# A change to a kernel

A Trainium2 kernel in Tile for eight cores. Each change is traced through the code before it is run; then its result is given, and at the end why.

## The inputs

From the reference program:

~~~python
D_MODEL = 1024
BATCH = 1
SEQ = 256
DEPTH = 2
GRID_W = 64
CTX_LEN = 256
HEAD_DIM = 128
FNET_GROUPS = 4
FNET_GROUP_DIM = 64
FNET_WIDTH = FNET_GROUPS * FNET_GROUP_DIM
GQA_Q_HEADS = 6
GQA_KV_HEADS = 2
GQA_GROUP = GQA_Q_HEADS // GQA_KV_HEADS
AB_IN_WIDTH = FNET_WIDTH + (GQA_Q_HEADS + 2 * GQA_KV_HEADS) * HEAD_DIM
AB_OUT_WIDTH = FNET_WIDTH + GQA_Q_HEADS * HEAD_DIM
ROPE_THETA = 10000.0
Q_BLOCK = 128
NA_HEADS = 8
NA_WIDTH = NA_HEADS * HEAD_DIM
NA_KH = 8
NA_KW = 16
NA_ROWS_PER_BLOCK = Q_BLOCK // GRID_W
NEG_INF = -1e30
N_EXPERTS = 64
TOP_K = 8
EXPERT_DIM = 256
SHARED_DIM = 256
ROUTE_SCALE = 2.5
MOE_BLOCK = 128
DN_ALPHA = (2 * DEPTH) ** 0.25
DN_BETA = (8 * DEPTH) ** -0.25
N_EVEN = (DEPTH + 1) // 2
N_ODD = DEPTH // 2
LN_EPS = 1e-6
RMS_EPS = 1e-6
kernel_name = "hybrid_fourier_gqa_natten_moe_deepnorm"
_drawn_inputs = setup_float32
def setup_float32(seed: int = 0) -> dict:
    key = jax.random.key(0)
    ks = iter(jax.random.split(key, 32))
    D = D_MODEL
    def nrm(shape, scale):
        return jax.random.normal(next(ks), shape, jnp.float32) * scale
    return {
        "x": nrm((BATCH, SEQ, D), 1.0),
        "c": nrm((BATCH, D), 1.0),
        "ctx": nrm((BATCH, CTX_LEN, D), 1.0),
        "c_ctx": nrm((D,), 1.0),
        "w_mod": nrm((DEPTH, D, 6 * D), 0.5 * D ** -0.5),
        "b_mod": nrm((DEPTH, 6 * D), 0.02),
        "ln1_g": 1.0 + nrm((DEPTH, D), 0.05),
        "ln1_b": nrm((DEPTH, D), 0.02),
        "ln2_g": 1.0 + nrm((DEPTH, D), 0.05),
        "ln2_b": nrm((DEPTH, D), 0.02),
        "ab_w_in": nrm((N_EVEN, D, AB_IN_WIDTH), D ** -0.5),
        "ab_w_fnet": nrm((N_EVEN, FNET_GROUPS, FNET_GROUP_DIM, FNET_GROUP_DIM), FNET_GROUP_DIM ** -0.5),
        "ab_q_norm": 1.0 + nrm((N_EVEN, HEAD_DIM), 0.05),
        "ab_k_norm": 1.0 + nrm((N_EVEN, HEAD_DIM), 0.05),
        "ab_w_out": nrm((N_EVEN, AB_OUT_WIDTH, D), AB_OUT_WIDTH ** -0.5 * DN_BETA),
        "na_w_in": nrm((N_ODD, D, 3 * NA_WIDTH), D ** -0.5),
        "na_rpb": nrm((N_ODD, NA_HEADS, 2 * NA_KH - 1, 2 * NA_KW - 1), 0.5),
        "na_w_out": nrm((N_ODD, NA_WIDTH, D), NA_WIDTH ** -0.5 * DN_BETA),
        "moe_w_router": nrm((DEPTH, D, N_EXPERTS), D ** -0.5),
        "moe_bias": nrm((DEPTH, N_EXPERTS), 0.01),
        "moe_w_gate": nrm((DEPTH, N_EXPERTS, D, EXPERT_DIM), D ** -0.5),
        "moe_w_up": nrm((DEPTH, N_EXPERTS, D, EXPERT_DIM), D ** -0.5),
        "moe_w_down": nrm((DEPTH, N_EXPERTS, EXPERT_DIM, D), EXPERT_DIM ** -0.5 * DN_BETA),
        "sh_w_gate": nrm((DEPTH, D, SHARED_DIM), D ** -0.5),
        "sh_w_up": nrm((DEPTH, D, SHARED_DIM), D ** -0.5),
        "sh_w_down": nrm((DEPTH, SHARED_DIM, D), SHARED_DIM ** -0.5 * DN_BETA),
    }
def setup_float32(seed=0):
    import zlib
    import numpy as np
    out = dict(_drawn_inputs(seed))
    spreads = {}
    factors = {'ctx': 3.64, 'ab_q_norm': 8.0, 'ab_k_norm': 8.0, 'na_rpb': 8.0}
    for name, (base, spread) in spreads.items():
        noise = np.random.default_rng([zlib.crc32(name.encode()), seed]).standard_normal(out[name].shape)
        drawn = base * np.exp(spread * noise) if base else spread * noise
        out[name] = __import__('jax').numpy.asarray(drawn.astype(out[name].dtype))
    for name, factor in factors.items():
        out[name] = (out[name] * factor).astype(out[name].dtype)
    return out
def setup_inputs():
    return {k: jnp.asarray(v).astype(jnp.bfloat16) for k, v in setup_float32(0).items()}
~~~

## The kernel

This version passes the check below. Parts that the changes do not touch are left out, as marked.

~~~python
import numpy as np
import ml_dtypes
import concourse.bass as bass
import concourse.tile as tile
from concourse import mybir
F32 = mybir.dt.float32
BF = mybir.dt.bfloat16
I32 = mybir.dt.int32
U32 = mybir.dt.uint32
AF = mybir.ActivationFunctionType
OP = mybir.AluOpType
AX = mybir.AxisListType
RG = [list(range(8))]
CHUNK = 128
ALL8 = ("core_a", "core_b", "hbm")
ALPHA = float((2 * 2) ** 0.25)
SCALE = float(128 ** -0.5)
BF_NP = ml_dtypes.bfloat16
def input_shard_spec():
    return {
        "w_mod": (None, None, ALL8),
        "b_mod": (None, ALL8),
        "moe_w_gate": (None, ALL8, None, None),
        "moe_w_up": (None, ALL8, None, None),
        "moe_w_down": (None, ALL8, None, None),
        "na_rpb": (None, ALL8, None, None),
    }
# ... lines 28 to 68 left out
    slot = np.arange(1, 129, dtype=np.float32)
# ... lines 70 to 85 left out
def kernel(tc, ins, outs):
# ... lines 87 to 90 left out
    with ExitStack() as st:
# ... lines 92 to 96 left out
        wk = phase.enter_context(tc.sbuf_pool(name="wkA", bufs=1))
        wk2 = phase.enter_context(tc.sbuf_pool(name="wkA2", bufs=2))
        psp = st.enter_context(tc.psum_pool(name="psp", bufs=6))
        psg = st.enter_context(tc.psum_pool(name="psg", bufs=1))
        def PS(name="ps"):
            return psp.tile([128, 512], F32, tag="ps", name=name)
        def PSB(name="psb"):
            return psp.tile([128, 1024], BF, tag="ps", name=name)
        def T(shape, dt, name, pool=con, **kw):
            return pool.tile(shape, dt, name=name, **kw)
        mult, add, sub = OP.mult, OP.add, OP.subtract
        V, S, G, P = nc.vector, nc.scalar, nc.gpsimd, nc.tensor
        pid = nc.sync.partition_id()
        pid = nc.sync.snap(pid)
        def after(dma, inst):
            tc.add_manual_dep(dma.ins, inst.ins.name,
                              mybir.DependencyInfo(mybir.DependencyClass.Sync, mybir.DependencyReason.DATA),
                              reason="load order")
        chain, gates, deep = [], [None], [2]
        def bulk(dst, src, gate=None):
            d = nc.sync.dma_start(dst, src)
            if gate is not None:
                gates[0] = gate
            if gates[0] is not None:
                after(d, gates[0])
            if len(chain) >= deep[0]:
                after(d, chain[-deep[0]])
            chain.append(d)
            return d
        vec = T([96, 128], BF, "vec")
        V.memset(vec[:], 0.0)
        ident = T([128, 128], BF, "ident")
# ... lines 129 to 132 left out
        GUB, DNB = 8, 8
        def gutile(shape, name):
            return wpool.tile(shape, BF, tag="gu", name=name, bufs=GUB)
# ... lines 136 to 157 left out
        zero = T([128, 1024], BF, "zero")
# ... lines 159 to 162 left out
        hdram = [nc.dram_tensor(f"hrows{l}", [8, 64 // (l + 1), 1024], BF) for l in range(2)]
        ydram = [[nc.dram_tensor(f"yrows{l}_{i}", [512 // (l + 1) + 128, 1024], BF) for i in range(2)] for l in range(2)]
        stk = [T([128, 64], BF, "stk0"), T([64, 32], BF, "stk1")]
# ... lines 166 to 174 left out
        shw = []
        nc.sync.dma_start(win[2][:, 0:4], wsrc[:, 0:4, 1024:1536])
        nc.sync.dma_start(win[2][:, 4:8], wsrc[:, 4:8, 1024:1536])
        def load_front(gate):
            nc.sync.dma_start(trig[:], tabs["trig"][bass.ds(pid * 128, 128), :].rearrange("p (c d) -> p c d", c=2))
            nc.sync.dma_start(perm[:], tabs["perm"][:, :])
            bulk(win[0][:], wsrc[:, :, 0:512], gate=gate)
            bulk(win[1][:], wsrc[:, :, 512:1024])
            nc.sync.dma_start(ft[:], tabs["ft"][bass.ds(pid * 64, 64), :].rearrange("p (c d) -> p c d", c=8))
            nc.sync.dma_start(bd[:], tabs["bd"][:, :].rearrange("p (c d) -> p c d", c=2))
            nc.sync.dma_start(wfn[:], ins["ab_w_fnet"][0].rearrange("(a g) c d -> (g c) a d", g=2))
# ... lines 186 to 204 left out
        def zero_rows(l, i, gate=None):
            for h in range(2 // (l + 1)):
                bulk(ydram[l][i][h * 256:(h + 1) * 256, :].rearrange("(a p) d -> p a d", p=128),
                     zero[:].unsqueeze(1).broadcast_to([128, 2, 1024]), gate=gate if h == 0 else None)
        def load_shared(l, gate=None):
            gu = gutile([128, 8, 2, 256], f"sgu{l}")
            bulk(gu[:, :, 0, :], ins["sh_w_gate"][l].rearrange("(k p) n -> p k n", p=128), gate=gate)
            bulk(gu[:, :, 1, :], ins["sh_w_up"][l].rearrange("(k p) n -> p k n", p=128))
            dn = wpool.tile([128, 2, 1024], BF, tag="dn", bufs=DNB, name=f"sdn{l}")
            bulk(dn[:], ins["sh_w_down"][l].rearrange("(k p) n -> p k n", p=128))
            shw.append((gu, dn))
        def load_gu(l, e, gate=None):
            gu = gutile([128, 8, 2, 256], f"gu{l}_{e}")
            bulk(gu[:, :, 0, :], ins["moe_w_gate"][l, e].rearrange("(k p) n -> p k n", p=128), gate=gate)
            bulk(gu[:, :, 1, :], ins["moe_w_up"][l, e].rearrange("(k p) n -> p k n", p=128))
            moe_w[l].append([gu, None])
        def load_dn(l, e):
            dn = wpool.tile([128, 2, 1024], BF, tag="dn", bufs=DNB, name=f"dn{l}_{e}")
            bulk(dn[:], ins["moe_w_down"][l, e].rearrange("(k p) n -> p k n", p=128))
            moe_w[l][e][1] = dn
        gtiles = [psg.tile([128, 512], F32, tag=f"g{i}", name=f"g{i}") for i in range(2)]
        ones = T([128, 128], BF, "ones")
# ... lines 227 to 238 left out
        warm = T([1, 1], BF, "warm")
# ... lines 240 to 246 left out
        def lnvec(i, l):
            o = 16 + 16 * i + 8 * l
            return vT[:, o:o + 8]
        xoT = T([128, 8, 64], F32, "xoT")
        def x_transpose():
            ps = PSB("xops")
            for k in range(8):
                P.transpose(ps[:, k * 64:(k + 1) * 64], xo[:, k * 128:(k + 1) * 128], ident[0:64, 0:64])
            V.tensor_copy(xoT[:], ps[:, 0:512].rearrange("p (k t) -> p k t", k=8))
# ... lines 256 to 270 left out
        def mod_vecs(l, al):
            mv = T([128, 6, 8, 2], F32, f"mv{l}")
            V.tensor_copy(mv[:].rearrange("p v k s -> p (v k) s"), al[:].rearrange("p r m s -> p (r m) s"))
            V.tensor_scalar(mv[:, 1], mv[:, 1], 1.0, None, add)
            return mv
        def folded(l, mv, vi, i, li, name):
            G_ = T([128, 8, 2], F32, f"G{name}")
            B_ = T([128, 8, 2], F32, f"B{name}")
            V.tensor_tensor(G_[:], mv[:, vi + 1], lnvec(i, li).unsqueeze(2).broadcast_to([128, 8, 2]), mult)
            V.tensor_tensor(B_[:], mv[:, vi + 1], lnvec(i + 1, li).unsqueeze(2).broadcast_to([128, 8, 2]), mult)
            V.tensor_tensor(B_[:], B_[:], mv[:, vi], add)
            return G_, B_
# ... lines 283 to 291 left out
        def modulate(dst, srct, mv, n_s, w):
            for s in range(n_s):
                sl = slice(s * w, (s + 1) * w)
                tmp = wrk.tile([128, 8, w], F32, tag="modtmp", name="modtmp")
                V.tensor_tensor(tmp[:], srct[:, :, sl], mv[:, 1, :, s:s + 1].broadcast_to([128, 8, w]), mult)
                V.tensor_tensor(dst[:, :, sl], tmp[:], mv[:, 0, :, s:s + 1].broadcast_to([128, 8, w]), add)
# ... lines 298 to 301 left out
        def project(ps, heads):
            for i, h in enumerate(heads):
                c0 = 256 + 128 * h
                j, o = c0 // 512, c0 % 512
                for k in range(8):
                    P.matmul(ps[:, i * 64:(i + 1) * 64], lhsT=win[j][:, k, o:o + 128], rhs=hoT[:, k, :],
                             start=(k == 0), stop=(k == 7))
        def rope(psv, nh, gain, name):
            g = T([128, 2, nh, 32], F32, f"{name}g", pool=wk)
            V.tensor_scalar(g[:].rearrange("p s h t -> p h s t"), psv.rearrange("p h (s t) -> p h s t", s=2),
                            gain, None, mult)
            rp = PS("rot")
            P.matmul(rp[:, 0:nh * 32], lhsT=perm[:], rhs=g[:, 0], start=True, stop=True)
            t1 = T([128, nh, 32], F32, f"{name}t1", pool=wk)
            V.tensor_tensor(t1[:], rp[:, 0:nh * 32].rearrange("p (h t) -> p h t", h=nh),
                            trig[:, 1:2, :].broadcast_to([128, nh, 32]), mult)
            V.tensor_tensor(g[:, 0], g[:, 0], trig[:, 0:1, :].broadcast_to([128, nh, 32]), mult)
            return g, t1
# ... lines 320 to 362 left out
        for i in range(4):
            P.matmul(psq[0:96, i:i + 1], lhsT=sqq[:, i // 2, 3 * (i % 2):3 * (i % 2) + 3, :].rearrange("p h t -> p (h t)"),
                     rhs=onec[:], start=True, stop=True)
        qg, qt1 = rope(pqv, 6, vT[:, 92:93], "q")
        qT = T([128, 2, 6, 32], BF, "qT", pool=wk)
        V.tensor_tensor(qT[:, 0], qg[:, 0], qt1[:], add)
        S.copy(qT[:, 1], qg[:, 1])
        rq = T([96, 4], F32, "rq", pool=wk)
        S.activation(rq[:], psq[0:96, 0:4], AF.Sqrt, bias=eps[0:96])
        S.activation(warm[:], rq[0:1, 0:1], AF.Exp)
        V.reciprocal(rq[:], rq[:])
        V.tensor_scalar(rq[:], rq[:], SCALE, None, mult)
# ... lines 375 to 383 left out
        for s in range(2):
            for g in range(2):
                i = 2 * s + g
                ps = PS("sc")
                n = 512 if s == 0 else 256
                kv = kall[:, :, g, :] if s == 0 else kall[:, :, g, 32:64]
                P.matmul(ps[0:96, 0:n], lhsT=qT[:, s, 3 * g:3 * g + 3, :].rearrange("p h t -> p (h t)"), rhs=kv,
                         start=True, stop=True)
                V.tensor_reduce(nmx[:, i:i + 1], ps[0:96, 0:n], axis=AX.X, op=OP.max)
                V.tensor_tensor(nmx[:, i:i + 1], nmx[:, i:i + 1], nrq[:, i:i + 1], mult)
                pb_ = T([96, 8, 64], BF, f"pb{g}", pool=wk) if s == 0 else pctx[g]
                dst = pb_[:] if s == 0 else pb_[:, :, 32:64]
                S.activation(dst, ps[0:96, 0:n].rearrange("p (r t) -> p r t", r=8), AF.Exp, bias=nmx[:, i:i + 1],
                             scale=rq[:, i:i + 1], accum_out=sums[:, i:i + 1])
                if i == 3:
                    S.activation(warm[:], sums[0:1, 3:4], AF.Sqrt)
                V.reciprocal(sums[:, i:i + 1], sums[:, i:i + 1])
                V.tensor_scalar(dst, dst, sums[:, i:i + 1], None, mult)
                pbs.append(pb_)
        for a in range(2):
            for q in range(2):
                ps = PS("fnps")
                P.matmul(ps[:, 0:64], lhsT=bd[:, q, :], rhs=wfn[:, a, :], start=True, stop=True)
                V.tensor_copy(mm[0:64, a, q, 0:64], ps[0:64, 0:64])
                S.copy(mm[64:128, a, q, 64:128], ps[64:128, 0:64])
        for cc_ in range(2):
            ps = PS("fc")
            for r in range(8):
                P.matmul(ps[:, 0:128], lhsT=vfa[:, r, 256 + cc_ * 128:256 + (cc_ + 1) * 128], rhs=ft[:, r, :],
                         start=(r == 0), stop=(r == 7))
            A = wk2.tile([128, 128], BF, tag="fA", name="fA")
            S.copy(A[:], ps[:, 0:128])
            p2 = PS("fd")
            P.matmul(p2[:, 0:64], lhsT=mm[:, cc_, 0, :], rhs=A[:, 0:64], start=True, stop=False)
            P.matmul(p2[:, 0:64], lhsT=mm[:, cc_, 1, :], rhs=A[:, 64:128], start=False, stop=True)
            S.copy(oT[:, cc_, :], p2[:, 0:64])
        ptss = []
        def p_trans(i):
            pt = PSB("pt")
            for r in range(8):
                P.transpose(pt[0:64, r * 96:(r + 1) * 96], pbs[i][:, r, :], ident[0:96, 0:96])
            pts = wk2.tile([64, 8, 96], BF, tag="pts", name="pts")
            V.tensor_copy(pts[:], pt[0:64, 0:768].rearrange("p (a q) -> p a q", a=8))
            ptss.append(pts)
        p_trans(0)
        for i in range(4):
            s, g = i // 2, i % 2
            if i < 3:
                p_trans(i + 1)
            po = PS("po")
            for r in range(8):
                P.matmul(po[:, 0:96], lhsT=vfa[:, r, g * 128:(g + 1) * 128], rhs=ptss[i][:, r, :],
                         start=(r == 0), stop=(r == 7))
            S.copy(oT[:, 2 + 3 * g:5 + 3 * g, s * 32:(s + 1) * 32], po[:, 0:96].rearrange("p (h t) -> p h t", h=3))
        def softmax_rows(sview, np_, n, scale, last):
            mx = wk2.tile([128, 1], F32, tag="mx", name="mx")[0:np_]
            V.tensor_reduce(mx[:], sview, axis=AX.X, op=OP.max)
            nm = wk2.tile([128, 1], F32, tag="nm", name="nm")[0:np_]
            V.tensor_scalar(nm[:], mx[:], -scale, None, mult)
            sm = wk2.tile([128, 1], F32, tag="sm", name="sm")[0:np_]
            pe = wk2.tile([128, n], F32, tag=f"pe{n}", name="pe")[0:np_]
            S.activation(pe[:], sview, AF.Exp, bias=nm[:], scale=scale, accum_out=sm[:])
            if last:
                S.activation(warm[:], sm[0:1, :], AF.Sqrt, scale=0.0)
            V.reciprocal(sm[:], sm[:])
            pb_ = wk2.tile([128, n], BF, tag=f"pb{n}", name="pbf")[0:np_]
            V.tensor_scalar(pb_[:], pe[:], sm[:], None, mult)
            return pb_
        def proj_out(w, oT_, nt):
            ps = PS("yps")
            pv = ps[:, 0:8 * nt].rearrange("p (k t) -> p k t", k=8)
            for dk in range(8):
                for c_ in range(8):
                    P.matmul(pv[:, dk, :], lhsT=w[:, c_, dk * 128:(dk + 1) * 128], rhs=oT_[:, c_, :],
                             start=(c_ == 0), stop=(c_ == 7))
            return pv
        def layernorm(yv, xres, mv, gi, nt, ns, nxt=None):
            w = nt // ns
            z = wrk.tile([128, 8, nt], F32, tag=f"z{nt}", name="z", bufs=1)
            for s in range(ns):
                sl = slice(s * w, (s + 1) * w)
                V.tensor_tensor(z[:, :, sl], yv[:, :, sl], mv[:, gi, :, s:s + 1].broadcast_to([128, 8, w]), mult)
            V.scalar_tensor_tensor(z[:], xres[:], ALPHA, z[:], mult, add)
            zz = wrk.tile([128, 8, 2, nt], BF, tag=f"zz{nt}", name="zz", bufs=1)
            S.activation(zz[:, :, 1, :], z[:], AF.Square)
            V.tensor_copy(zz[:, :, 0, :], z[:])
            ps = PS("lnps")
            for k in range(8):
                P.matmul(ps[:, 0:2 * nt], lhsT=ones[:], rhs=zz[:, k, :, :], start=(k == 0), stop=(k == 7))
            mean = wrk.tile([128, nt], F32, tag=f"mean{nt}", name="mean", bufs=1)
            V.tensor_copy(mean[:], ps[:, 0:nt])
            var = wrk.tile([128, nt], F32, tag=f"var{nt}", name="var", bufs=1)
            V.tensor_tensor(var[:], mean[:], mean[:], mult)
            V.scalar_tensor_tensor(var[:], ps[:, nt:2 * nt], 1e-6, var[:], add, sub)
            rstd = wrk.tile([128, nt], F32, tag=f"rstd{nt}", name="rstd", bufs=1)
            V.tensor_scalar(var[:], var[:], 1e-6, None, OP.max)
            S.activation(rstd[:], var[:], AF.Sqrt)
            if nxt is not None:
                S.activation(warm[:], rstd[0:1, 0:1], nxt)
            V.reciprocal(rstd[:], rstd[:])
            xn = wrk.tile([128, 8, nt], F32, tag=f"xn{nt}", name="xn", bufs=1)
            V.tensor_tensor(xn[:], z[:], mean[:].unsqueeze(1).broadcast_to([128, 8, nt]), sub)
            V.tensor_tensor(xn[:], xn[:], rstd[:].unsqueeze(1).broadcast_to([128, 8, nt]), mult)
            return xn
        def affine(dst, xn, g, b, nt, ns, eng=None):
            eng = eng or V
            w = nt // ns
            for s in range(ns):
                sl = slice(s * w, (s + 1) * w)
                tmp = wrk.tile([128, 8, w], F32, tag=f"aff{w}", name="aff", bufs=1)
                eng.tensor_tensor(tmp[:], xn[:, :, sl], g(s).broadcast_to([128, 8, w]), mult)
                eng.tensor_tensor(dst[:, :, sl], tmp[:], b(s).broadcast_to([128, 8, w]), add)
        def gather_tok(src, nt, name):
            al = T([128, 8, 8, nt], BF, name, pool=wk, tag="tok8")
            with tc.collective(replica_groups=RG, shared_outs=[al[:]], sems=1) as cc:
                (rv,) = cc.sems
                inc = cc.remote_dma_broadcast_einops(al[:], src[:], remote_sem=rv, repeat="R p k t -> S p R k t")
                cc.wait_inc(rv, inc, acquire=[al[:]])
            return al
        def moe(l, h2f, nt, more=None, tail_loads=None, done_hook=None, rs_hook=None):
            NT = 8 * nt
            NC = NT // 128
# ... lines 506 to 509 left out
            def shared():
                sgu = shw[l][0]
                pgs = PS("shg")
                for j in range(2):
                    for hc in range(2):
                        for k in range(8):
                            P.matmul(pgs[:, (2 * j + hc) * nt:(2 * j + hc + 1) * nt], lhsT=sgu[:, k, j, hc * 128:(hc + 1) * 128],
                                     rhs=h2[:, k, :], start=(k == 0), stop=(k == 7))
                ssl = T([128, 2 * nt], BF, f"ssl{l}", pool=wk)
                S.activation(ssl[:], pgs[:, 0:2 * nt], AF.Silu)
                sact = T([128, 2, nt], BF, f"sact{l}", pool=wk)
                V.tensor_tensor(sact[:].rearrange("p a t -> p (a t)"), ssl[:], pgs[:, 2 * nt:4 * nt], mult)
                return sact
            ps = PSB("htp")
            for k in range(8):
                P.transpose(ps[0:nt, k * 128:(k + 1) * 128], h2[:, k, :], ident[:])
            htok = T([nt, 1024], BF, f"htok{l}", pool=wk)
            S.copy(htok[:], ps[0:nt, :])
            hd = hdram[l]
            gall = T([8, 8, nt], BF, f"gall{l}")
            with tc.collective(replica_groups=RG, shared_outs=[hd[:, :, :], gall[:]], sems=2) as cc:
                inc0 = cc.remote_dma_broadcast_einops(hd[:, :, :], htok[:], remote_sem=cc.sems[0], repeat="R t d -> S R t d")
                ps = PS("rt")
                for j, hh in enumerate((h2, lo)):
                    for k in range(8):
                        P.matmul(ps[0:nt, 0:64], lhsT=hh[:, k, :], rhs=wr[l][:, k, :], start=(j == 0 and k == 0), stop=(j == 1 and k == 7))
                sc = T([nt, 64], F32, f"sc{l}")
                S.activation(sc[:], ps[0:nt, 0:64], AF.Tanh, scale=0.5)
                V.tensor_scalar(sc[:], sc[:], 0.5, 0.5, mult, add)
                se = T([nt, 64], F32, f"se{l}")
# ... lines 540 to 551 left out
                ps = PSB("gtp")
                P.transpose(ps[0:64, 0:nt], gt[:], ident[0:nt, 0:nt])
                gT = T([64, nt], BF, f"gT{l}")
                V.tensor_copy(gT[:], ps[0:64, 0:nt])
# ... lines 556 to 560 left out
            for c_ in range(NC):
                P.transpose(pg_[:, c_ * 8:(c_ + 1) * 8], gv[:, c_ * 128:(c_ + 1) * 128], ident[0:8, 0:8])
            pgv = pg_[:, 0:8 * NC].rearrange("p (a b) -> p a b", a=NC)
            mk = T([128, NC, 8], BF, f"mk{l}", pool=wk)
# ... lines 565 to 567 left out
            V.tensor_copy(rtab[:, 0:NC, :, 3], pgv)
            pp = PS("posT")
            for c_ in range(NC):
                for j in range(c_ + 1):
                    P.matmul(pp[:, c_ * 8:(c_ + 1) * 8], lhsT=(tri if j == c_ else one1)[:], rhs=mk[:, j, :],
                             start=(j == 0), stop=(j == c_))
            cps = PS("cnt")
            for c_ in range(NC):
                P.matmul(cps[:, 0:8], lhsT=one1[:], rhs=mk[:, c_, :], start=(c_ == 0), stop=(c_ == NC - 1))
# ... lines 577 to 579 left out
            def onehot(pos, behind=None):
                A = wk2.tile([128, NC, 128], BF, tag="oneh", name="oneh", bufs=3)
                for c_ in range(NC):
                    oi = V.tensor_scalar(A[:, c_, :], iota[:], pos(c_), None, OP.is_equal)
                    if behind:
                        tc.add_manual_dep(oi.ins, behind[1], NoS, reason="order")
                return A
            def slots(ohs, rhss, name, behind=None):
                n = len(ohs)
                pl = PS("pl")
                for j in range(n):
                    for c_ in range(NC):
                        pi = P.matmul(pl[:, 4 * j:4 * j + 4], lhsT=ohs[j][:, c_, :], rhs=rhss[j](c_), start=(c_ == 0), stop=(c_ == NC - 1))
                        if behind:
                            tc.add_manual_dep(pi.ins, behind[0], NoS, reason="order")
                lf = T([128, n, 4], F32, f"lf{name}", pool=wk)
                V.tensor_copy(lf[:].rearrange("p a b -> p (a b)"), pl[:, 0:4 * n])
                gi = T([128, n], U32, f"gi{name}", pool=wk)
                glist.append(V.tensor_tensor(gi[:], lf[:, :, 0], lf[:, :, 1], add))
                V.scalar_tensor_tensor(lf[:, :, 0], lf[:, :, 2], base[:, 2 * l + 1:2 * l + 2], lf[:, :, 0], mult, add)
                si = T([128, n], U32, f"si{name}", pool=wk)
                V.scalar_tensor_tensor(si[:], lf[:, :, 0], base[:, 2 * l:2 * l + 1], lf[:, :, 1], add, add)
                return [(gi[:, j:j + 1], si[:, j:j + 1], lf[:, j, 3:4]) for j in range(n)]
            xgall = T([128, 9, 1024], BF, f"xg{l}", pool=wk, tag="xg")
            def gather(gi, e):
                xg = xgall[:, e, :]
                G.indirect_dma_start(out=xg, out_offset=None, in_=hd[:, :, :].rearrange("r t d -> (r t) d"),
                                     in_offset=bass.IndirectOffsetOnAxis(gi, 0))
                return xg
            def tr(xg):
                pt = PSB("xgT")
                for k in range(8):
                    ti = P.transpose(pt[:, k * 128:(k + 1) * 128], xg[:, k * 128:(k + 1) * 128], ident[:])
                ptv = pt[:].rearrange("p (k t) -> p k t", k=8)
                xa = wk2.tile([128, 4, 128], BF, tag="xTa", name="xTa", bufs=2)
                xb = wk2.tile([128, 4, 128], BF, tag="xTb", name="xTb", bufs=2)
                S.copy(xa[:], ptv[:, 0:4])
                ci_ = V.tensor_copy(xb[:], ptv[:, 4:8])
                if not xcp:
                    xcp.extend((ti.ins.name, ci_.ins.name))
                return xa, xb
            for g_ in gtiles if l == 0 else ():
                P.matmul(g_[:], lhsT=zero[0:1, 0:128], rhs=zero[0:1, 0:512], start=True, stop=True)
            def up(x, gu, reg=None):
                sh = (lambda a: a) if reg is None else (lambda a: a.shape_from_register(reg))
                pg = gtiles[len(acts) % 2]
                for j in range(2):
                    for hc in range(2):
                        o = (2 * j + hc) * 128
                        for k in range(8):
                            P.matmul(sh(pg[:, o:o + 128]), lhsT=gu[:, k, j, hc * 128:(hc + 1) * 128], rhs=sh(x[k // 4][:, k % 4, :]),
                                     start=(k == 0), stop=(k == 7))
                sl_ = wk2.tile([128, 256], BF, tag="silu", name="silu")
                S.activation(sl_[:], pg[:, 0:256], AF.Silu)
                act = wk2.tile([128, 2, 128], BF, tag="act", name="act")
                V.tensor_tensor(act[:].rearrange("p a t -> p (a t)"), sl_[:], pg[:, 256:512], mult)
                return act
            def down(act, dn, si, ga, yd):
                ob = wk2.tile([128, 1024], BF, tag="ob", name="ob", bufs=3)
                for half in range(2):
                    po = PS("dn")
                    for hc in range(2):
                        P.matmul(po[:], lhsT=act[:, hc, :], rhs=dn[:, hc, half * 512:(half + 1) * 512], start=(hc == 0), stop=(hc == 1))
                    if half == 0:
                        S.activation(ob[:, 0:512], po[:], AF.Copy, scale=ga)
                    else:
                        obs.append(V.tensor_scalar(ob[:, 512:1024], po[:], ga, None, mult))
                return G.indirect_dma_start(out=yd[:, :], out_offset=bass.IndirectOffsetOnAxis(si, 0),
                                     in_=ob[:], in_offset=None, compute_op=add)
            def overflow():
                cnt = T([128, 8], F32, f"cnt{l}", pool=wk)
                V.tensor_copy(cnt[:], cps[:, 0:8])
                c8 = T([128, 8], F32, f"c8{l}", pool=wk)
                V.max(c8[:], cnt[:])
                flag = T([128, 1], F32, f"flag{l}", pool=wk)
                if l == 0:
                    V.scalar_tensor_tensor(flag[:], c8[:, 0:1], -float(CHUNK), c8[:, 1:2], add, OP.max)
                    V.tensor_scalar(flag[:], flag[:], CHUNK + 0.5, None, OP.is_gt)
                else:
                    V.tensor_scalar(flag[:], c8[:, 0:1], CHUNK + 0.5, None, OP.is_gt)
                cl = T([1, 9], F32, f"cl{l}", pool=wk)
                V.tensor_copy(cl[:, 0:8], cnt[0:1, :])
                V.tensor_scalar(cl[:, 8:9], c8[0:1, 0:1], -float(CHUNK), None, add)
                cli = T([1, 9], I32, f"cli{l}", pool=wk)
                V.tensor_scalar(cli[:], cl[:], 1.0, float(CHUNK), OP.max, OP.min)
                widths.append(cli)
                flagi = T([1, 1], I32, f"flagi{l}", pool=wk)
                V.tensor_copy(flagi[:], flag[0:1, :])
                if l == 0:
                    ci8 = T([128, 8], U32, f"ci8{l}", pool=wk)
                    V.max_index(ci8[:], c8[:], cnt[:])
                    ohx = T([128, 1, 8], F32, f"ohx{l}", pool=wk)
                    V.tensor_scalar(ohx[:, 0, :], cnt[:], c8[:, 0:1], None, OP.is_equal)
                    t3 = T([128, NC, 8], F32, f"t3{l}", pool=wk)
                    V.tensor_tensor(t3[:], posT[:], ohx[:].broadcast_to([128, NC, 8]), mult)
                    posx = T([128, NC], F32, f"posx{l}", pool=wk)
                    V.tensor_reduce(posx[:], t3[:], axis=AX.X, op=add)
                    posxb = T([128, NC], F32, f"posxb{l}", pool=wk)
                    V.tensor_scalar(posxb[:], posx[:], -float(CHUNK), None, add)
                    V.tensor_tensor(t3[:], rtab[:, 0:NC, :, 3], ohx[:].broadcast_to([128, NC, 8]), mult)
                    V.tensor_reduce(posx[:], t3[:], axis=AX.X, op=add)
                    nfl = T([128, 1], F32, f"nfl{l}", pool=wk)
                    V.tensor_scalar(nfl[:], flag[:], -1.0, 1.0, mult, add)
                    rtx = T([128, NC, 4], BF, f"rtx{l}", pool=wk)
                    V.tensor_copy(rtx[:], rtab[:, 0:NC, 0, :])
                    V.tensor_scalar(rtx[:, :, 3], posx[:], nfl[:], None, mult)
                    ex = nc.sync.value_load(ci8[0:1, 0:1], min_val=0, max_val=7)
                    gux = gutile([128, 8, 2, 256], "gux")
                    bulk(gux[:, :, 0, :], ins["moe_w_gate"][l, bass.ds(ex, 1)].rearrange("e (k p) n -> p (e k) n", p=128))
                    bulk(gux[:, :, 1, :], ins["moe_w_up"][l, bass.ds(ex, 1)].rearrange("e (k p) n -> p (e k) n", p=128))
                    dnx = wpool.tile([128, 2, 1024], BF, tag="dn", bufs=DNB, name="dnx")
                    bulk(dnx[:], ins["moe_w_down"][l, bass.ds(ex, 1)].rearrange("e (k p) n -> p (e k) n", p=128))
                if l == 0:
                    return flagi, posxb, rtx, gux, dnx
                return flagi, None, None, None, None
            lists, xgs, xts, acts, glist, obs, widths, scats, xcp = [], [], [], [], [], [], [], [], []
            NoS = mybir.DependencyInfo(mybir.DependencyClass.NoSync, mybir.DependencyReason.SCHED_ONLY)
            def route(es, behind=None):
                ohs = [onehot(lambda c_, e=e: posT[:, c_, e:e + 1], behind) for e in es]
                lists.extend(slots(ohs, [lambda c_, e=e: rtab[:, c_, e, :] for e in es], f"{l}_{es[0]}", behind))
                for e in es:
                    xgs.append(gather(lists[e][0], e))
            route((0,))
            route((1, 2))
            flagi, posxb, rtx, gux, dnx = overflow()
            if tail_loads is not None:
                tail_loads()
            wts = [tuple(w) for w in moe_w[l]]
            if l == 0:
                wts.append((gux, dnx))
            NX = len(wts)
            _, ns_ = nc.values_load_multi_w_load_instructions(
                widths[0][0:1, 0:NX], engines=[mybir.EngineType.PE], min_val=1, max_val=CHUNK,
                skip_runtime_bounds_check_because="clamped to [1, CHUNK] where the widths are computed")
            regs = [nc.tensor.shape_register(e) for e in range(NX)]
            for e in range(0, NX, 4):
                nc.tensor.move_shape(regs[e:e + 4], [[(1, n)] for n in ns_[e:e + 4]])
            route((3, 4))
            xts.append(tr(xgs[0]))
            xts.append(tr(xgs[1]))
            acts.append(up(xts[0], wts[0][0], regs[0]))
            route((5, 6, 7), xcp)
            if l == 0:
                A = onehot(lambda c_: posxb[:, c_:c_ + 1], xcp)
                lists += slots([A], [lambda c_: rtx[:, c_, :]], f"{l}_x", xcp)
                xgs.append(gather(lists[8][0], 8))
            def step(e):
                if e + 2 < NX:
                    xts.append(tr(xgs[e + 2]))
                if e + 1 < NX:
                    acts.append(up(xts[e + 1], wts[e + 1][0], regs[e + 1]))
                if True:
                    scats[:] = [down(acts[e], wts[e][1], lists[e][1], lists[e][2], yds[e % 2])]
            for e in range(NX - 1):
                step(e)
            order = (1, 0) if l == 0 else (0, 1)
            rs = T([128, 8, 1024], BF, f"rs{l}", pool=wpool, tag="wout")[0:2 * nt]
            incs = {}
            def send(cc, i):
                incs[i] = cc.remote_dma_broadcast_einops(rs[i * nt:(i + 1) * nt], yds[i][0:NT, :], remote_sem=cc.sems[i],
                                                         rearrange="R (S t) d -> S t R d", sizes={"t": nt})
            with tc.collective(replica_groups=RG, shared_outs=[rs[:]], sems=2) as cc:
                step(NX - 1)
                if done_hook is not None:
                    done_hook(obs[-1])
                sact = shared()
                fl = nc.values_load(flagi[:], min_val=0, max_val=1)
                with tc.If(fl > 0):
                    with tc.For_i(0, 8) as ei:
                        guf, dnf = wts[0]
                        for j, nm in enumerate(("moe_w_gate", "moe_w_up")):
                            nc.sync.dma_start(guf[:, :, j, :], ins[nm][l, bass.ds(ei, 1)].rearrange("e (k p) n -> p (e k) n", p=128))
                        nc.sync.dma_start(dnf[:], ins["moe_w_down"][l, bass.ds(ei, 1)].rearrange("e (k p) n -> p (e k) n", p=128))
                        for ch in range(1, NT // CHUNK):
                            pf = wk2.tile([128, NC, 1], F32, tag="pf", name="pf", bufs=1)
                            V.tensor_scalar(pf[:], posT[:, :, bass.ds(ei, 1)], -float(CHUNK * ch), None, add)
                            rf = wk2.tile([128, NC, 4], BF, tag="rf", name="rf", bufs=1)
                            V.tensor_copy(rf[:], rtab[:, 0:NC, bass.ds(ei, 1), :].rearrange("p a b c -> p (a b) c"))
                            ((gi, si, ga),) = slots([onehot(lambda c_: pf[:, c_, :])], [lambda c_: rf[:, c_, :]], f"{l}_f{ch}")
                            down(up(tr(gather(gi, 0)), guf), dnf, si, ga, yds[order[1]])
                n0 = len(nc.cur_bb.bb.instructions)
                for i in order:
                    send(cc, i)
                for ins_ in nc.cur_bb.bb.instructions[n0:]:
                    tc.add_manual_dep(ins_, scats[-1].ins.name,
                                      mybir.DependencyInfo(mybir.DependencyClass.NoSync, mybir.DependencyReason.SCHED_ONLY),
                                      reason="send order")
                for i in order:
                    cc.wait_inc(cc.sems[i], incs[i], acquire=[rs[i * nt:(i + 1) * nt]])
            S.activation(warm[:], sact[0:1, 0, 0:1], AF.Sqrt, scale=0.0)
            if rs_hook is not None:
                rseen = T([1, 1], BF, f"rseen{l}")
                rs_hook(V.tensor_copy(rseen[:], rs[0:1, 0, 0:1]))
            ps = PS("rsum")
            for dk in range(8):
                o = ps[:, dk * nt:(dk + 1) * nt]
                for hc in range(2):
                    P.matmul(o, lhsT=shw[l][1][:, hc, dk * 128:(dk + 1) * 128], rhs=sact[:, hc, :], start=(hc == 0), stop=False)
                for r in range(8):
                    P.matmul(o, lhsT=rs[:, r, dk * 128:(dk + 1) * 128], rhs=stk[l][:], start=False, stop=(r == 7))
            return ps[:, 0:8 * nt].rearrange("p (k t) -> p k t", k=8)
        psr = PS("flipps")
        P.matmul(psr[:], lhsT=flip[:], rhs=raw[:].rearrange("p a b c -> p (a b c)"), start=True, stop=True)
        rawf = psr[:].rearrange("p (a b c) -> p a b c", a=2, b=4)
        for qc in range(2):
            bt = wk2.tile([128, 4, 64], F32, tag="bt", name="bt")
            V.tensor_tensor(bt[:], rawf[:, qc], msk[:, 0:1, :].broadcast_to([128, 4, 64]), mult)
            V.tensor_tensor(bt[:], bt[:], msk[:, 1:2, :].broadcast_to([128, 4, 64]), add)
            V.tensor_copy(bias[:, qc, :, 0, :], bt[:].rearrange("p a (b c) -> p (a b) c", c=32))
        yv = proj_out(wout, oT, 64)
        mv, G2, B2 = mv0, G2_0, B2_0
        xn = layernorm(yv, xoT, mv, 2, 64, 2, AF.Silu)
        h2 = T([128, 8, 64], F32, "h2f_0")
        affine(h2, xn, lambda s: G2[:, :, s:s + 1], lambda s: B2[:, :, s:s + 1], 64, 2)
        x1 = T([128, 8, 64], F32, "x1_0")
        affine(x1, xn, lambda s: lnvec(0, 0).unsqueeze(2), lambda s: lnvec(1, 0).unsqueeze(2), 64, 1, eng=G)
        phase.close()
        wk = phase.enter_context(tc.sbuf_pool(name="wkB", bufs=1))
# ... lines 798 to 800 left out
        def load_e(l, e, gate=None):
            load_gu(l, e, gate=gate)
            load_dn(l, e)
# ... lines 804 to 807 left out
        def load_mod1(hh):
            for h2_ in range(2):
                bulk(wmod[1][hh][:, h2_ * 4:h2_ * 4 + 4, :], src1[:, h2_ * 4:h2_ * 4 + 4, hh * 384:(hh + 1) * 384])
        def loads_routed(gate):
            for e in range(5, 8):
                load_e(0, e, gate if e == 5 else None)
                if e == 5:
                    zero_rows(0, 1)
        def loads_tail():
            load_shared(0)
        def loads_rs(gate):
# ... lines 819 to 821 left out
            load_mod1(1)
            wna.append(gutile([128, 8, 3, 128], "wna"))
            for j in range(3):
                bulk(wna[0][:, :, j, :], ins["na_w_in"][0].rearrange("(k p) n -> p k n", p=128)[:, :, bass.ds(pid * 128 + j * 1024, 128)])
# ... lines 826 to 828 left out
            wout2.append(wpool.tile([128, 8, 1024], BF, tag="wout", name="wout2"))
            for q in range(4):
                bulk(wout2[0][:, 2 * q:2 * q + 2], wo2[:, 2 * q:2 * q + 2])
        ff = moe(0, h2, 64, loads_routed, loads_tail, rs_hook=loads_rs)
        def mod_layer1():
            mine1, _ = mod_mine(1)
            al1 = T([128, 8, 6, 2], F32, "modall1")
            with tc.collective(replica_groups=RG, shared_outs=[al1[:]], sems=1) as cc:
                (rv,) = cc.sems
                inc = cc.remote_dma_broadcast_einops(al1[:], mine1[:], remote_sem=rv, repeat="R p m s -> S p R m s")
                cc.wait_inc(rv, inc, acquire=[al1[:]])
            mv1 = mod_vecs(1, al1)
            V.tensor_scalar(mv1[:, 4], mv1[:, 4], 1.0, None, add)
            G2_1, B2_1 = folded(1, mv1, 3, 0, 1, "2_1")
            G3, B3 = folded(1, mv1, 0, 2, 0, "3")
            return mv1, G2_1, B2_1, G3, B3
        mv1, G2_1, B2_1, G3, B3 = mod_layer1()
        xn = layernorm(ff, x1, mv, 5, 64, 2, AF.Exp)
        hl = T([128, 8, 64], BF, "hl")
        affine(hl, xn, lambda s: G3[:, :, s:s + 1], lambda s: B3[:, :, s:s + 1], 64, 2)
        x2l = T([128, 8, 32], F32, "x2l")
        affine(x2l, xn[:, :, 0:32], lambda s: lnvec(2, 0).unsqueeze(2), lambda s: lnvec(3, 0).unsqueeze(2), 32, 1)
        wna = wna[0]
        mv, G2, B2 = mv1, G2_1, B2_1
        phase.close()
        wk = phase.enter_context(tc.sbuf_pool(name="wkC", bufs=1))
        wk2 = phase.enter_context(tc.sbuf_pool(name="wkC2", bufs=2))
# ... lines 856 to 858 left out
        for e in range(2, 8):
            load_e(1, e, hsync if e == 2 else None)
            if e == 4:
                zero_rows(1, 0)
                zero_rows(1, 1)
        load_shared(1)
        psq, psk = PS("nq"), PS("nk")
        for k in range(8):
            P.matmul(psq[:, 0:256], lhsT=wna[:, k, 0, :], rhs=ha[:, :, k, 0:32], start=(k == 0), stop=(k == 7))
        for k in range(8):
            P.matmul(psk[:], lhsT=wna[:, k, 1, :], rhs=ha[:, :, k, :], start=(k == 0), stop=(k == 7))
        nq = T([128, 256], BF, "nqs", pool=wk)
        nk_ = T([128, 512], BF, "nks", pool=wk)
        S.copy(nq[:], psq[:, 0:256])
        V.tensor_copy(nk_[:], psk[:])
        nv = T([128, 4, 128], BF, "nvs", pool=wk)
        psv = PS("nv")
        for k in range(8):
            P.matmul(psv[:], lhsT=wna[:, k, 2, :], rhs=ha[:, :, k, :], start=(k == 0), stop=(k == 7))
        nvT = T([128, 512], BF, "nvT", pool=wk)
        S.copy(nvT[:], psv[:])
        ps = PSB("nvp")
        for c_ in range(4):
            P.transpose(ps[:, c_ * 128:(c_ + 1) * 128], nvT[:, c_ * 128:(c_ + 1) * 128], ident[:])
        V.tensor_copy(nv[:], ps[:, 0:512].rearrange("p (a b) -> p a b", a=4))
        npT = T([128, 4, 2, 128], BF, "npT", pool=wk)
        for qc in range(2):
            ps = PS("nsc")
            P.matmul(ps[:], lhsT=nq[:, qc * 128:(qc + 1) * 128], rhs=nk_[:], start=True, stop=True)
            sb = wk2.tile([128, 512], F32, tag="nsb", name="nsb")
            V.scalar_tensor_tensor(sb[:], ps[:], SCALE, bias[:, qc].rearrange("p r s t -> p (r s t)"), mult, add)
            pb_ = softmax_rows(sb[:], 128, 512, 1.0, qc == 1)
            pt = PSB("npt")
            for i in range(4):
                P.transpose(pt[:, i * 128:(i + 1) * 128], pb_[:, i * 128:(i + 1) * 128], ident[:])
            V.tensor_copy(npT[:, :, qc, :], pt[:, 0:512].rearrange("p (a q) -> p a q", a=4))
        pso = PS("no")
        for i in range(4):
            P.matmul(pso[:, 0:256], lhsT=nv[:, i, :], rhs=npT[:, i, :, :], start=(i == 0), stop=(i == 3))
        no = T([128, 256], BF, "nosb", pool=wk)
        V.tensor_copy(no[:], pso[:, 0:256])
        oT1 = T([128, 8, 32], BF, "oT1")
        with tc.collective(replica_groups=RG, shared_outs=[oT1[:]], sems=1) as cc:
            (rv,) = cc.sems
            inc = cc.remote_dma_broadcast_einops(oT1[:], no[:], remote_sem=rv, rearrange="R p (S t) -> S p R t")
            cc.wait_inc(rv, inc, acquire=[oT1[:]])
        yv = proj_out(wout2[0], oT1, 32)
        xn = layernorm(yv, x2l, mv, 2, 32, 1, AF.Silu)
        h2 = T([128, 8, 32], F32, "h2f_1")
        affine(h2, xn, lambda s: G2[:, :, s:s + 1], lambda s: B2[:, :, s:s + 1], 32, 1)
        x3 = T([128, 8, 32], F32, "x3")
        affine(x3, xn, lambda s: lnvec(0, 1).unsqueeze(2), lambda s: lnvec(1, 1).unsqueeze(2), 32, 1, eng=G)
        phase.close()
        wk = phase.enter_context(tc.sbuf_pool(name="wkD", bufs=1))
        wk2 = phase.enter_context(tc.sbuf_pool(name="wkD2", bufs=2))
        ff = moe(1, h2, 32)
        xn = layernorm(ff, x3, mv, 5, 32, 1)
        xf = T([128, 8, 32], BF, "xf")
        affine(xf, xn, lambda s: lnvec(2, 1).unsqueeze(2), lambda s: lnvec(3, 1).unsqueeze(2), 32, 1)
        ps = PSB("fin")
        for k in range(8):
            P.transpose(ps[0:32, k * 128:(k + 1) * 128], xf[:, k, :], ident[:])
        xr = T([32, 1024], BF, "xr")
        V.tensor_copy(xr[:], ps[0:32, :])
        fin = T([32, 8, 1024], BF, "fin", pool=wpool, tag="wout")
        with tc.collective(replica_groups=RG, shared_outs=[fin[:]], sems=1) as cc:
            (rv,) = cc.sems
            inc = cc.remote_dma_broadcast_einops(fin[:], xr[:], remote_sem=rv, repeat="R p d -> S p R d")
            cc.wait_inc(rv, inc, acquire=[fin[:]])
        nc.sync.dma_start(out[0].rearrange("(r p) d -> p r d", r=8), fin[:])
~~~

## The check

Each version is built for the chip and then run in the instruction-level simulator with its race detector on. The run must end, and the outputs must be finite and agree with the reference within bounds. A version can fail by a data race, a semaphore race, a deadlock, NaN or inf, wrong values, a read of memory that it has not written, or a refusal by the build. The simulator fills memory that was never written with NaN and refuses most reads of bytes that still belong to an earlier tile. Tile gives a tile its slot at its first write; tiles of one tag take their slots in the order in which the code first writes them, while other ready work may be reordered; a deadlock over slots is found when the kernel is built. The race detector takes semaphore waits and drains, with what follows from them, as order. Queue order serves between TensorE's matmuls and transposes, except in the row-tile case below; on another engine it does not order a compute instruction's write after an earlier compute instruction's read, whatever the distance. It also counts as data races, when nothing orders them, two engines on one PSUM bank and 32-partition quadrant, reads included; two matmuls from different row tiles of one tiling mode into one bank and quadrant; and two Pool instructions in which different Q7 cores both read or both write the same 16 partitions, the cores being counted from each operand's start partition. A wait on an engine's compute instruction covers its earlier compute instructions. Most reads of SBUF or PSUM bytes last written under another tensor's name are refused, padding included.

## Change 1, to the kernel above

~~~diff
--- before.py
+++ after.py
@@ -449,6 +449,13 @@
             pb_ = wk2.tile([128, n], BF, tag=f"pb{n}", name="pbf")[0:np_]
             V.tensor_scalar(pb_[:], pe[:], sm[:], None, mult)
             return pb_
+        NoS = mybir.DependencyInfo(mybir.DependencyClass.NoSync, mybir.DependencyReason.SCHED_ONLY)
+        def keep_warm(n, behind):
+            ps = PS("warmps")
+            for _ in range(n):
+                m = P.matmul(ps[:], lhsT=ident[:], rhs=zero[:, 0:512], start=True, stop=True)
+                tc.add_manual_dep(m.ins, behind.ins.name, NoS, reason="order")
+            return m
         def proj_out(w, oT_, nt):
             ps = PS("yps")
             pv = ps[:, 0:8 * nt].rearrange("p (k t) -> p k t", k=8)
@@ -457,7 +464,7 @@
                     P.matmul(pv[:, dk, :], lhsT=w[:, c_, dk * 128:(dk + 1) * 128], rhs=oT_[:, c_, :],
                              start=(c_ == 0), stop=(c_ == 7))
             return pv
-        def layernorm(yv, xres, mv, gi, nt, ns, nxt=None):
+        def layernorm(yv, xres, mv, gi, nt, ns, nxt=None, wait=0):
             w = nt // ns
             z = wrk.tile([128, 8, nt], F32, tag=f"z{nt}", name="z", bufs=1)
             for s in range(ns):
@@ -469,7 +476,9 @@
             V.tensor_copy(zz[:, :, 0, :], z[:])
             ps = PS("lnps")
             for k in range(8):
-                P.matmul(ps[:, 0:2 * nt], lhsT=ones[:], rhs=zz[:, k, :, :], start=(k == 0), stop=(k == 7))
+                lnmm = P.matmul(ps[:, 0:2 * nt], lhsT=ones[:], rhs=zz[:, k, :, :], start=(k == 0), stop=(k == 7))
+            if wait:
+                keep_warm(wait, lnmm)
             mean = wrk.tile([128, nt], F32, tag=f"mean{nt}", name="mean", bufs=1)
             V.tensor_copy(mean[:], ps[:, 0:nt])
             var = wrk.tile([128, nt], F32, tag=f"var{nt}", name="var", bufs=1)
@@ -599,6 +608,7 @@
                 V.scalar_tensor_tensor(lf[:, :, 0], lf[:, :, 2], base[:, 2 * l + 1:2 * l + 2], lf[:, :, 0], mult, add)
                 si = T([128, n], U32, f"si{name}", pool=wk)
                 V.scalar_tensor_tensor(si[:], lf[:, :, 0], base[:, 2 * l:2 * l + 1], lf[:, :, 1], add, add)
+                plast.append(pi)
                 return [(gi[:, j:j + 1], si[:, j:j + 1], lf[:, j, 3:4]) for j in range(n)]
             xgall = T([128, 9, 1024], BF, f"xg{l}", pool=wk, tag="xg")
             def gather(gi, e):
@@ -692,15 +702,18 @@
                 if l == 0:
                     return flagi, posxb, rtx, gux, dnx
                 return flagi, None, None, None, None
-            lists, xgs, xts, acts, glist, obs, widths, scats, xcp = [], [], [], [], [], [], [], [], []
-            NoS = mybir.DependencyInfo(mybir.DependencyClass.NoSync, mybir.DependencyReason.SCHED_ONLY)
+            lists, xgs, xts, acts, glist, obs, widths, scats, xcp, plast = [], [], [], [], [], [], [], [], [], []
             def route(es, behind=None):
                 ohs = [onehot(lambda c_, e=e: posT[:, c_, e:e + 1], behind) for e in es]
                 lists.extend(slots(ohs, [lambda c_, e=e: rtab[:, c_, e, :] for e in es], f"{l}_{es[0]}", behind))
                 for e in es:
                     xgs.append(gather(lists[e][0], e))
             route((0,))
+            if l == 1:
+                keep_warm(2, plast[-1])
             route((1, 2))
+            if l == 1:
+                keep_warm(2, plast[-1])
             flagi, posxb, rtx, gux, dnx = overflow()
             if tail_loads is not None:
                 tail_loads()
@@ -715,6 +728,8 @@
             for e in range(0, NX, 4):
                 nc.tensor.move_shape(regs[e:e + 4], [[(1, n)] for n in ns_[e:e + 4]])
             route((3, 4))
+            if l == 1:
+                keep_warm(8, plast[-1])
             xts.append(tr(xgs[0]))
             xts.append(tr(xgs[1]))
             acts.append(up(xts[0], wts[0][0], regs[0]))
@@ -743,6 +758,11 @@
                 if done_hook is not None:
                     done_hook(obs[-1])
                 sact = shared()
+                ps = PS("rsum")
+                for dk in range(8):
+                    for hc in range(2):
+                        sm_ = P.matmul(ps[:, dk * nt:(dk + 1) * nt], lhsT=shw[l][1][:, hc, dk * 128:(dk + 1) * 128],
+                                       rhs=sact[:, hc, :], start=(dk == 0 and hc == 0), stop=False)
                 fl = nc.values_load(flagi[:], min_val=0, max_val=1)
                 with tc.If(fl > 0):
                     with tc.For_i(0, 8) as ei:
@@ -766,15 +786,13 @@
                                       reason="send order")
                 for i in order:
                     cc.wait_inc(cc.sems[i], incs[i], acquire=[rs[i * nt:(i + 1) * nt]])
-            S.activation(warm[:], sact[0:1, 0, 0:1], AF.Sqrt, scale=0.0)
+            S.activation(warm[:], rs[0:1, 0, 0:1], AF.Sqrt, scale=0.0)
+            keep_warm(30 if l == 0 else 24, sm_)
             if rs_hook is not None:
                 rseen = T([1, 1], BF, f"rseen{l}")
                 rs_hook(V.tensor_copy(rseen[:], rs[0:1, 0, 0:1]))
-            ps = PS("rsum")
             for dk in range(8):
                 o = ps[:, dk * nt:(dk + 1) * nt]
-                for hc in range(2):
-                    P.matmul(o, lhsT=shw[l][1][:, hc, dk * 128:(dk + 1) * 128], rhs=sact[:, hc, :], start=(hc == 0), stop=False)
                 for r in range(8):
                     P.matmul(o, lhsT=rs[:, r, dk * 128:(dk + 1) * 128], rhs=stk[l][:], start=False, stop=(r == 7))
             return ps[:, 0:8 * nt].rearrange("p (k t) -> p k t", k=8)
@@ -843,7 +861,7 @@
             G3, B3 = folded(1, mv1, 0, 2, 0, "3")
             return mv1, G2_1, B2_1, G3, B3
         mv1, G2_1, B2_1, G3, B3 = mod_layer1()
-        xn = layernorm(ff, x1, mv, 5, 64, 2, AF.Exp)
+        xn = layernorm(ff, x1, mv, 5, 64, 2, AF.Exp, 26)
         hl = T([128, 8, 64], BF, "hl")
         affine(hl, xn, lambda s: G3[:, :, s:s + 1], lambda s: B3[:, :, s:s + 1], 64, 2)
         x2l = T([128, 8, 32], F32, "x2l")
@@ -871,6 +889,12 @@
         nk_ = T([128, 512], BF, "nks", pool=wk)
         S.copy(nq[:], psq[:, 0:256])
         V.tensor_copy(nk_[:], psk[:])
+        npT = T([128, 4, 2, 128], BF, "npT", pool=wk)
+        nsc = []
+        for qc in range(2):
+            ps = PS("nsc")
+            P.matmul(ps[:], lhsT=nq[:, qc * 128:(qc + 1) * 128], rhs=nk_[:], start=True, stop=True)
+            nsc.append(ps)
         nv = T([128, 4, 128], BF, "nvs", pool=wk)
         psv = PS("nv")
         for k in range(8):
@@ -881,10 +905,8 @@
         for c_ in range(4):
             P.transpose(ps[:, c_ * 128:(c_ + 1) * 128], nvT[:, c_ * 128:(c_ + 1) * 128], ident[:])
         V.tensor_copy(nv[:], ps[:, 0:512].rearrange("p (a b) -> p a b", a=4))
-        npT = T([128, 4, 2, 128], BF, "npT", pool=wk)
         for qc in range(2):
-            ps = PS("nsc")
-            P.matmul(ps[:], lhsT=nq[:, qc * 128:(qc + 1) * 128], rhs=nk_[:], start=True, stop=True)
+            ps = nsc[qc]
             sb = wk2.tile([128, 512], F32, tag="nsb", name="nsb")
             V.scalar_tensor_tensor(sb[:], ps[:], SCALE, bias[:, qc].rearrange("p r s t -> p (r s t)"), mult, add)
             pb_ = softmax_rows(sb[:], 128, 512, 1.0, qc == 1)
@@ -919,7 +941,8 @@
         for k in range(8):
             P.transpose(ps[0:32, k * 128:(k + 1) * 128], xf[:, k, :], ident[:])
         xr = T([32, 1024], BF, "xr")
-        V.tensor_copy(xr[:], ps[0:32, :])
+        V.tensor_copy(xr[:, 0:512], ps[0:32, 0:512])
+        S.copy(xr[:, 512:1024], ps[0:32, 512:1024])
         fin = T([32, 8, 1024], BF, "fin", pool=wpool, tag="wout")
         with tc.collective(replica_groups=RG, shared_outs=[fin[:]], sems=1) as cc:
             (rv,) = cc.sems
~~~

### Trace

1. Hunks in order.
 - `NoS` moves to kernel scope; new `keep_warm(n, behind)` writes one `ps`-tag bank from `ident` and `zero`.
 - `layernorm` gains `wait=0`, keeps `lnmm`, and may call `keep_warm`.
 - `slots` appends its last matmul to `plast`; the list is created beside `lists`, and the local `NoS` is dropped.
 - Layer 1 gains `keep_warm` of 2, 2 and 8 after three `route` calls.
 - The shared-expert matmuls of `rsum` move before `tc.If`, with `start=(dk == 0 and hc == 0)`.
 - The `warm` activation reads `rs` instead of `sact`; `keep_warm(30 or 24, sm_)` is added; the old `PS("rsum")` and its matmuls go.
 - The call of layernorm after `mod_layer1` passes 26.
 - `npT` and both `nsc` matmuls move ahead of `nv`.
 - The final `xr` copy is split between VectorE and ScalarE.

2. Names. `keep_warm` and `NoS` are bound before `moe` runs, and `onehot` and `slots` find `NoS` in the enclosing scope. `plast` is bound before the first `route((0,))`, so the append in `slots` finds it. `pi` is the value left by the j and c_ loops, each with at least one trip. The call `layernorm(ff, x1, mv, 5, 64, 2, AF.Exp, 26)` binds nxt=Exp and wait=26. `ps` in `moe` is set in the collective body and not rebound before the later loop: `shared` uses `pgs`, `slots` uses `pl`, and `keep_warm` has a local `ps`.

3. `keep_warm` operands: `lhsT=ident[:]` is [128,128] bf16, `rhs=zero[:, 0:512]` is [128,512] bf16, and the output is 128 x 512 fp32 = 2 KiB per partition, one bank. Is `zero` filled? Its memset lies in lines left out, but `zero_rows` sends `zero[:]` whole to DRAM as the initial value of accumulating rows, so columns 0:512 already had to be written. `ident[:]` is used whole in `tr`. Nothing reads the warm bank. Each of the n matmuls has `start=True`, which clears bits of that bank alone, and two live tiles do not share a bank.

4. Can the dependencies of `keep_warm` form a cycle? `behind` is `plast[-1]`, `lnmm` or `sm_`, each a TensorE instruction earlier in the code. The edges are NoSync, so only issue order on one engine is fixed. Every edge points backwards in program order, and the `ps` tag is also first written in that order: `pl`, `warmps`, `pl`, `warmps`. A `warmps` slot has only TensorE as its user and needs no reader before release. No cycle appears.

5. The `rsum` bits. Layer 0 has nt=64: dk=0 uses columns 0:64, dk=3 uses 192:256, dk=7 uses 448:512, all in one bank. The first matmul has `start=True`, M=128, so it clears the whole 2 KiB on all four quadrants, then writes 0:64. For dk=0, hc=1 the bit is set and it adds. For dk=3, hc=0, `start=False` meets a clear bit, so it overwrites; hc=1 adds. dk=7 is the same. Later come the eight `rs` matmuls per dk, all `start=False`, and the last of each eight has `stop=True`. The Trainium skill's PSUM page gives exactly this idiom: `first_mm` only on the first matmul issued in the bank, with later groups on disjoint columns. Had the old `start=(hc == 0)` been kept, dk=1 would have cleared dk=0's bits before its `rs` terms. It was not kept. Layer 1 has 32 columns per dk, 256 in all, and its bits go likewise.

6. Could dk=1 be issued ahead of the clearing matmul? Columns are disjoint, but all sixteen write one bank of one tile, and two TensorE instructions there get queue order. All sixteen need the same `sact`, written by one VectorE instruction, and the same `shw[l][1]`, filled by one DMA, and the slot comes at the first write. Their operands become ready together, and the queue keeps code order.

7. Different row heights: in layer 1 `rs` and `stk1` have 64 rows while the shared matmuls have 128. These are not two row tiles of one tiling mode, and both kinds start at partition 0. TensorE queue order serves.

8. `rsum` now lives across the `If`. The fallback needs `pl`, `pt` and two `po`, with gate/up in `gtiles`. That is four `ps` tiles at most in flight beside `rsum`, of six slots. No fallback matmul touches the `rsum` bank, so its bits and sums survive a taken or untaken branch.

9. Does the earlier read of `shw[l][1]` deadlock on the `dn` slots? The fallback holds `wts[0]` to the end of the `If`. In layer 0 ten `dn` tiles are named: eight experts, `dnx`, `sdn0`, for eight slots. `dnx` can take a slot released after `down` of e=1 and `sdn0` one released after e=2; both precede the `If`, and slots come from a free pool rather than a fixed rotation. `sgu0` has the same shape of demand, ten `gu` tiles with `gu0_0` held, and `shared()` already sits before the `If`. In layer 1 `sdn1` is the ninth and needs e=1's slot, freed in `step(1)`. In the load chain `sdn` follows expert loads and `dnx`, so nothing needed to free its slot waits behind it. The loads in `loads_rs` (partly left out) come after the `rs` read. The chain ends.

10. The send block: `n0` is taken after the `If`, so the moved matmuls are not among the instructions tied to `scats[-1]`. Their position before the `If` leaves semaphore counts of `cc.sems` untouched.

11. `S.activation(warm[:], rs[0:1, 0, 0:1], AF.Sqrt, scale=0.0)`: shape [1,1], partition 0, column 0, belonging to `rs[0:nt]`, covered by `cc.wait_inc(..., acquire=...)` before it. The value is finite, so Sqrt sees 0. The new ScalarE read is an ordinary access that the release of the `wout` slot must cover. The removed `sact` read carried no other wait: `sact` is still read by TensorE with its own dependency.

12. `layernorm` with wait=26: `lnps` is complete and read by VectorE from its own bank, while `warmps` is another bank. The 26 matmuls neither clear nor write `lnps`.

13. Attention of layer 1: `ps` order becomes nq, nk, nsc0, nsc1, nv, nvp, npt0, npt1, no. The first six fill the six slots; npt0 takes nq's slot, freed by `S.copy(nq[:], psq[:, 0:256])`. `nq` and `nk_` are written before the moved `nsc` matmuls in code order. `nsc[0]` and `nsc[1]` are separate tiles and each is read once by `scalar_tensor_tensor`. `npT` is only named earlier, still first written by the copies.

14. The split `xr` copy: `ps` is bf16 [128,1024], one bank, and both halves are in quadrant 0. VectorE and ScalarE reading it together would be a collision even as reads. Does anything order them? Both are accesses to one tile, and Tile serialises any same-bank pair of two engines within a tensor, so a semaphore separates them. The outputs are disjoint columns 0:512 and 512:1024, and the broadcast from `xr[:]` depends on both. All 1024 columns are written.

15. Weighing: every new read has a writer and every new wait points backwards. The riskiest access is the open `rsum` bank with a single `start`: `start=(dk == 0 and hc == 0)` on the first matmul and `start=False` on all `rs` terms. The forecast is that the version passes.

Verdict before the run: it passes the check (chance of passing: 88 in 100).

### Result

The version deadlocked.

~~~text
concourse.bass_interp.DeadlockException: Deadlock detected!
Tile pl_1736 (needed by I-1711, BassTileConditionalBlock from kernel.py::767) is waiting for a slot of tag 'ps' of pool 'psp' (bufs=6); only 1 of that tag's slots is held (by rsum_1680), but this control-flow block can't start until as many are free as its body uses.
If the tiles on a line above must be live at the same time, raise bufs= for their tag or give some of them another tag.
Core 0, ins I-1983, InstRemoteDMABroadcastHostgenTriggerAnt from kernel.py::754 deadlocked waiting for instruction I-1811, InstDMACopy from kernel.py::657 to complete in instruction I-1983
Core 0, ins I-1983, InstRemoteDMABroadcastHostgenTriggerAnt from kernel.py::754 deadlocked waiting for instruction I-1896, InstDMACopy from kernel.py::657 to complete in instruction I-1983
Core 0, ins I-1984, InstRemoteWaitInc from kernel.py::788 deadlocked waiting for instruction I-1983, InstRemoteDMABroadcastHostgenTriggerAnt from kernel.py::754 to start in instruction I-1984
Core 0, ins I-1985, InstRemoteWaitInc from kernel.py::788 deadlocked waiting for instruction I-1983, InstRemoteDMABroadcastHostgenTriggerAnt from kernel.py::754 to complete in instruction I-1985
Core 0, ins I-1985, InstRemoteWaitInc from kernel.py::788 deadlocked waiting for instruction I-1984, InstRemoteWaitInc from kernel.py::788 to start in instruction I-1985
Core 0, ins I-1986, InstActivation from kernel.py::789 deadlocked waiting for instruction I-1985, InstRemoteWaitInc from kernel.py::788 to complete in instruction I-1986
Core 0, ins I-1988, InstMatmult from kernel.py::456 deadlocked waiting for instruction I-1976, InstMatmult from kernel.py::652 to start in instruction I-1988
Core 0, ins I-1989, InstMatmult from kernel.py::456 deadlocked waiting for instruction I-1988, InstMatmult from kernel.py::456 to start in instructi
~~~

## Why change 1 failed

Another version passed the same check. Against the failing version:

~~~diff
--- before.py
+++ after.py
@@ -758,11 +758,6 @@
                 if done_hook is not None:
                     done_hook(obs[-1])
                 sact = shared()
-                ps = PS("rsum")
-                for dk in range(8):
-                    for hc in range(2):
-                        sm_ = P.matmul(ps[:, dk * nt:(dk + 1) * nt], lhsT=shw[l][1][:, hc, dk * 128:(dk + 1) * 128],
-                                       rhs=sact[:, hc, :], start=(dk == 0 and hc == 0), stop=False)
                 fl = nc.values_load(flagi[:], min_val=0, max_val=1)
                 with tc.If(fl > 0):
                     with tc.For_i(0, 8) as ei:
@@ -777,6 +772,12 @@
                             V.tensor_copy(rf[:], rtab[:, 0:NC, bass.ds(ei, 1), :].rearrange("p a b c -> p (a b) c"))
                             ((gi, si, ga),) = slots([onehot(lambda c_: pf[:, c_, :])], [lambda c_: rf[:, c_, :]], f"{l}_f{ch}")
                             down(up(tr(gather(gi, 0)), guf), dnf, si, ga, yds[order[1]])
+                ps = PS("rsum")
+                P.matmul(ps[:, 0:8 * nt], lhsT=zero[0:1, 0:128], rhs=zero[0:1, 0:8 * nt], start=True, stop=False)
+                for dk in range(8):
+                    for hc in range(2):
+                        sm_ = P.matmul(ps[:, dk * nt:(dk + 1) * nt], lhsT=shw[l][1][:, hc, dk * 128:(dk + 1) * 128],
+                                       rhs=sact[:, hc, :], start=False, stop=False)
                 n0 = len(nc.cur_bb.bb.instructions)
                 for i in order:
                     send(cc, i)
@@ -794,7 +795,7 @@
             for dk in range(8):
                 o = ps[:, dk * nt:(dk + 1) * nt]
                 for r in range(8):
-                    P.matmul(o, lhsT=rs[:, r, dk * 128:(dk + 1) * 128], rhs=stk[l][:], start=False, stop=(r == 7))
+                    P.matmul(o, lhsT=rs[:, r, dk * 128:(dk + 1) * 128], rhs=stk[l][:], start=False, stop=(dk == 7 and r == 7))
             return ps[:, 0:8 * nt].rearrange("p (k t) -> p k t", k=8)
         psr = PS("flipps")
         P.matmul(psr[:], lhsT=flip[:], rhs=raw[:].rearrange("p a b c -> p (a b c)"), start=True, stop=True)
~~~

The moved `ps = PS("rsum")` and its sixteen matmuls stand before `with tc.If(fl > 0):`, and the `rs` matmuls that finish the same bank come after `send` and `cc.wait_inc`. So `rsum` takes one of the six `ps` slots and keeps it across the block.

The message gives the deciding rule: a control-flow block cannot start until as many slots of the tag are free as its body uses. In layer 0, NT = 512, so `for ch in range(1, NT // CHUNK)` unrolls three trips. Each trip names four `ps` tiles (`pl`, `xgT`, two `dn`), twelve in all for six slots. The count charged is not printed; since five free slots did not suffice, it must be six.

The circle: the block waits for `rsum`'s slot; `rsum` waits for its `rs` matmuls; those wait for the count of the sends; I-1983 waits for DMA copies I-1811 and I-1896. Their line 657 stands five lines below `down`'s matmul at 652, which is where its scatter stands, and both numbers lie between the block's I-1711 and the send's I-1983, where only the block calls `down`.

The repair puts the tile and its matmuls after the block, so its first write follows the block's tiles. That cures the cycle. The added zero matmul and `start=False` do not bear on the slot. In the passing kernel, `PS("rsum")` stood after the waits.

On a chip. The build stops while the instructions are being ordered, so no program exists and nothing reaches a chip.

The trace in hindsight. Step 8 went wrong: "That is four `ps` tiles at most in flight beside `rsum`, of six slots." It counted one trip of `ch` and assumed that the block takes slots tile by tile. The printed constants give three trips in layer 0, hence twelve tiles, and a Tile `If` is scheduled as one discrete unit, so a tile held open over it had to be tested against the whole body. Step 8 asked whether the bank's sums survive the branch, not whether the branch can begin while `rsum` is unreleased, although its release lies behind `send`. Step 15 inherits this: its "every new wait points backwards" is false, since the block's wait for a slot points forward to the `rs` matmuls that release `rsum`. It also names bank clearing as the riskiest access.

In layer 1, NT = 256 gives one trip and four tiles, so step 8's count fits only there; whether that layer alone would build was not run.

Step 6's question about one `start` clearing the bank did not decide the result. In the passing version a zero matmul over all `8 * nt` columns comes first.

To carry over. When a tile's first write moves ahead of an `If` or loop block and its last read stays behind it, count the tag's tiles over the whole unrolled body and check that the block can start with that slot held, above all where the release depends on the block's own work.
